# Two-layer hybrid trunk: gated causal mixer, shared key/value projection, blockwise attention

A Trainium2 kernel in Tile, and a series of changes to it. Each change is traced through the code, then its result is given.

The kernel normalises and modulates the input, runs a gated layer over eight heads, projects shared keys and values, and runs a sixteen-head attention layer with its output projection. Weights stream in and are split into a high and a low F32R part, and most products are three matmuls into PSUM; some projections use a seven-product scheme in `proj_s`. The PSUM pools `psP` (5 tiles) and `psA` (3 tiles) each hold one-bank tiles, and the Scalar and Vector engines evacuate them. Side work such as modulation sums, residuals and saves is hooked into the projection loops through the `at` dictionaries, keyed by loop index. Tile draws the semaphores and slot waits from the accesses in code order.

## The inputs

The reference program's inputs, by name, type and shape:

~~~text
x: float32 [1, 512, 2048]
c: float32 [1, 2048]
ada_w: float32 [2, 2048, 6144]
ada_b: float32 [2, 6144]
g_pre: float32 [2, 2048]
g_post: float32 [2, 2048]
a_w_in: float32 [1, 2048, 16400]
a_conv_w: float32 [1, 4, 4096]
a_conv_b: float32 [1, 4096]
a_gate_b: float32 [1, 16]
a_g_head: float32 [1, 4096]
a_w_out: float32 [1, 4096, 2048]
kv_ada_w: float32 [2048, 4096]
kv_ada_b: float32 [4096]
kv_g: float32 [2048]
kv_w: float32 [2048, 4096]
b_w_in: float32 [1, 2048, 4096]
b_rel: float32 [1, 16, 257]
b_w_out: float32 [1, 2048, 2048]
~~~

## The kernel

This version passes the check below. Parts that the changes do not touch are left out, as marked.

~~~python
from contextlib import ExitStack
import numpy as np
import concourse.bass as bass
import concourse.tile as tile
from concourse import mybir
from concourse._compat import with_exitstack
F32 = mybir.dt.float32
F32R = mybir.dt.float32r
AF = mybir.ActivationFunctionType
ALU = mybir.AluOpType
AX = mybir.AxisListType
P = 128
D = 2048
S = 512
KT = D // P
NH = 8
DK = 256
DV = 512
INNER = 4096
V0 = 4096
O0 = V0 + INNER
Z0 = O0 + INNER
G0 = Z0 + INNER
BH = 16
EPS = 1e-6
NEG = -1.0e30
REL = 257
EXTW = 640
AHEAD = 300
PAIRS = [(0, 1), (2, 3)]
BLOCKS = [(0, 2), (2, 6), (6, 10), (10, 14), (14, 16)]
FIRST = 4
HALF_KV = 8
QUARTERS = 12
AHEAD_ALL = False
KEY_PAIRS = [6, 7, 8, 8, 8, 8, 8, 8]
HEAD_PAIRS = 6
ATT_PAIRS = 8
UNITS = KT // 2
def unit_order(f):
    return [*range(f, f + 1), 0, *range(f + 1, UNITS), *range(1, f)] if f < UNITS else [*range(UNITS)]
# ... lines 42 to 55 left out
    def add(mat, kts, col):
        out.append((mat, [([(k, col, 512) for k in kts], False)]))
    def tile_b(mat, col, k0=0, k1=KT):
        for k in range(k0, k1, 2):
            add(mat, [k, k + 1], col)
# ... lines 61 to 95 left out
def out_steps(k0):
    if k0 == 0:
        return [(None, g) for g in range(4)]
    return [(None, g) for g in range(3)] + [(0, 3), (1, 3)]
CB = 0
KVB = CB + 96
GPRE = KVB + 32
GPOST = GPRE + 32
KVG = GPOST + 32
CW = KVG + 16
CBIAS = CW + 128
GHEAD = CBIAS + 32
GB = GHEAD + 32
NCOL = GB + 2
@with_exitstack
def hybrid_trunk(ctx, tc, xT, xN, c, adaT, cols, wst, wg, ext, kc, out):
    nc = tc.nc
    order = stream()
    const = ctx.enter_context(tc.tile_pool(name="const", bufs=1))
    dram = ctx.enter_context(tc.tile_pool(name="scr", bufs=1, space=bass.MemoryType.DRAM))
    xp = ctx.enter_context(tc.tile_pool(name="xp", bufs=KT))
    psP = ctx.enter_context(tc.tile_pool(name="psP", bufs=5, space=bass.MemoryType.PSUM))
    psA = ctx.enter_context(tc.tile_pool(name="psA", bufs=3, space=bass.MemoryType.PSUM))
    def pool(name, bufs=1, **kw):
        return tc.tile_pool(name=name, bufs=bufs, reuse_waits="tile", **kw)
    wp = ctx.enter_context(tc.tile_pool(name="wp", bufs=3))
    ysc = dram.tile([NH, P, 4, S], F32, name="ysc")
    vrow = [dram.tile([4, P, S], F32, name=f"vrow{h}") for h in range(NH)]
    scd = dram.tile([D], F32, name="scd")
    gsc = dram.tile([2, NH, S], F32, name="gsc")
    xsc = dram.tile([4, P, D], F32, name="xsc")
    nsc = [[dram.tile([P, S], F32, name=f"nsc{i}_{k}") for k in range(KT // 2)] for i in range(2)]
    ggd = dram.tile([2, KT, P], F32, name="ggd")
    bsc = dram.tile([BH, P, EXTW], F32, name="bsc")
    ksc = [dram.tile([P, 2, S], F32, name=f"ksc{i}") for i in range(BH // 2)]
    vsc = [dram.tile([4, P, S], F32, name=f"vsc{g}") for g in range(4)]
    y2c = [dram.tile([P, 2, S], F32, name=f"y2c{i}") for i in range(BH // 2)]
    cl = const.tile([P, NCOL], F32, name="cl")
    kcs = const.tile([P, 144], F32, name="kcs")
    cst = const.tile([P, 4], F32, name="cst")
    mod = const.tile([P, 128], F32, name="mod")
    amul = const.tile([P, 3 * KT], F32, name="amul")
    ggate = const.tile([P, 2 * KT], F32, name="ggate")
    ssq = const.tile([P, 16], F32, name="ssq")
    rsn = const.tile([P, 4], F32, name="rsn")
    ssum = const.tile([P, S], F32, name="ssum")
    aT = const.tile([P, 4, NH], F32, name="aT")
# ... lines 143 to 147 left out
    def col(i):
        return cl[:, i : i + 1]
    wpos = [0, 0, 0]
    def split(hi, lo, src):
        cast = nc.scalar.copy(hi, src)
        nc.vector.tensor_tensor(lo, src, hi.bitcast(F32), op=ALU.subtract)
        return cast
# ... lines 155 to 159 left out
    def rawtile(name):
        return wp.tile([P, 1024], F32, tag="raw", name=name, bufs=3)
    def load():
# ... lines 163 to 169 left out
        if sevens:
            t = wsp[0].tile([P, 1024], F32, tag="ws", name=f"ws{i}", bufs=2)
# ... lines 172 to 182 left out
    def stage():
# ... lines 184 to 188 left out
        with tc.high_priority(ahead[0]):
            if u == 0:
                load()
            hi = wp.tile([P, 1024], F32R, tag="hi", name=f"wh{i}_{u}")
            lo = wp.tile([P, 1024], F32R, tag="lo", name=f"wl{i}_{u}")
# ... lines 194 to 212 left out
    def mm(ps, a, b, start, stop):
        nc.tensor.matmul(ps, a, b, start=start, stop=stop)
    def mm3(ps, ah, al, bh, bl, start, stop):
        mm(ps, ah, bh, start, False)
        mm(ps, ah, bl, False, False)
        mm(ps, al, bh, False, stop)
    def proj_v(mat, k, n, pss, first, last):
        hi, lo = wpiece(mat)
        for m, ps in enumerate(pss):
            t = slice(m * P, (m + 1) * P)
            for j in range(n):
                w = slice(j * 512, (j + 1) * 512)
                mm3(ps, h1[k + j][:, 0, t], h1[k + j][:, 1, t], hi[:, w], lo[:, w], k + j == first, k + j == last)
    def proj_b(mat, xs, pss, ms=range(4), kts=KT, at={}, late=0):
        held = []
        for k0 in range(0, kts, 2):
            if k0 in at:
                at[k0]()
            held.append((k0, *wpiece(mat)))
            if k0 >= kts - 2 * late and k0 < kts - 2:
                continue
            for group in [[pm] for pm in zip(pss, ms)] if k0 == kts - 2 else [list(zip(pss, ms))]:
                for ka, hi, lo in held:
                    for j in range(2):
                        k = ka + j
                        x = xs(k) if callable(xs) else xs[k]
                        w = slice(j * 512, (j + 1) * 512)
                        for ps, m in group:
                            t = slice(m * P, (m + 1) * P)
                            mm3(ps, x[:, 0, t], x[:, 1, t], hi[:, w], lo[:, w], k == 0, k == kts - 1)
            held.clear()
    def proj_s(mat, xs, ss, f, z1, z2, name, at={}):
        h0, h1_ = slice(0, 256), slice(256, 512)
        D, C, A, B = [newp(f"ps_{n}{name}") for n in "dcab"]
        begun = set()
        def acc(hi, lo, ps, cols, b, x, last=False):
            start = id(ps) not in begun
            begun.add(id(ps))
            w = slice(b * P, (b + 1) * P)
            mm3(ps[:, cols], hi[:, w], lo[:, w], x[:, 0, :], x[:, 1, :], start, last)
        def plain(k, hi, lo, halves=(0, 1)):
            for t in halves:
                for j in range(2):
                    acc(hi, lo, (A, B)[t], slice(0, S), 2 * j + t, xs[2 * k + j])
        def seven(k):
            s, x0, x1 = ss[k], xs[2 * k], xs[2 * k + 1]
            d = [(D, h0, 0, x0[:, :, h0]), (D, h1_, 5, s[1])]
            c = [(C, h0, 4, s[2]), (C, h1_, 3, s[0])]
            a = [(A, h0, 2, x1[:, :, h0]), (A, h1_, 6, x1[:, :, h1_])]
            return d, c, a, [(B, h0, 1, s[3])]
        order_ = unit_order(f)
        first = 0
        if f < UNITS:
            for n in range(2):
                if n in at:
                    at[n]()
            p, w = wpiece(mat), wpiece(mat)
            d, c, a, b = seven(0)
            plain(f, *p, (0,))
            for step in a + d + c:
                acc(*w, *step)
            plain(f, *p, (1,))
            acc(*w, *b[0])
            first = 2
        for i in range(first, UNITS):
            k = order_[i]
            if i in at:
                at[i]()
            w = wpiece(mat)
            if k >= f:
                plain(k, *w)
                continue
            d, c, a, b = seven(k)
            end = i == UNITS - 1
            steps = d + c + a + b if end or i == 0 else [d[0], a[0], b[0], d[1], c[0], c[1], a[1]]
            for step in steps:
                acc(*w, *step, end and (step[0] is B or step[1] is h1_))
        with tc.high_priority(AHEAD):
            nc.scalar.copy(z1[:, 0, :], D[:, h0])
            nc.vector.tensor_tensor(z2[:, 1, :], z1[:, 0, :], D[:, h1_], op=ALU.subtract)
            nc.vector.tensor_tensor(z1[:, 1, :], z2[:, 1, :], C[:, h0], op=ALU.add)
            nc.vector.tensor_tensor(z2[:, 0, :], C[:, h1_], z2[:, 1, :], op=ALU.subtract)
            nc.vector.tensor_tensor(z2[:, 1, :], C[:, h1_], z1[:, 1, :], op=ALU.subtract)
            nc.vector.tensor_tensor(z1, z1, A.rearrange("p (a t) -> p a t", a=2), op=ALU.add)
            if f < UNITS:
                nc.vector.tensor_tensor(z2, z2, B.rearrange("p (a t) -> p a t", a=2), op=ALU.add)
            else:
                nc.vector.tensor_tensor(z2[:, 0, :], z2[:, 0, :], B[:, h0], op=ALU.add)
    def half_sums(raw, pl, tag, name, bufs):
        a11, a12, a21, a22 = (raw[:, i // 2, i % 2, :] for i in range(4))
        nc.vector.tensor_tensor(a11, a11, a21, op=ALU.subtract)
        nc.vector.tensor_tensor(a21, a21, a22, op=ALU.subtract)
        nc.vector.tensor_tensor(a22, a22, a11, op=ALU.add)
        nc.vector.tensor_tensor(a12, a12, a22, op=ALU.subtract)
        out = []
        for h in range(2):
            s = pl.tile([P, 2, S], F32R, tag=tag, name=f"{name}_{h}", bufs=bufs)
            split(s[:, 0, :], s[:, 1, :], raw[:, h].rearrange("p a t -> p (a t)"))
            out.append(s)
        return out[1][:, :, :256], out[1][:, :, 256:], out[0][:, :, :256], out[0][:, :, 256:]
    def three_sums(raw, pl, name, bufs):
        a11, a12, a21, a22 = (raw[:, i // 2, i % 2, :] for i in range(4))
        nc.vector.tensor_tensor(a11, a11, a21, op=ALU.subtract)
        nc.vector.tensor_tensor(a22, a22, a11, op=ALU.add)
        nc.vector.tensor_tensor(a12, a12, a22, op=ALU.subtract)
        s3 = pl.tile([P, 2, 256], F32R, tag="s3", name=f"{name}_3", bufs=bufs)
        split(s3[:, 0, :], s3[:, 1, :], a11)
        s = pl.tile([P, 2, S], F32R, tag="s42", name=f"{name}_42", bufs=bufs)
        split(s[:, 0, :].rearrange("p (a t) -> p a t", a=2), s[:, 1, :].rearrange("p (a t) -> p a t", a=2), raw[:, :, 1, :])
        return [None, s[:, :, 256:], s3, s[:, :, :256]]
    def newp(name):
        return psP.tile([P, S], F32, tag="p", name=name)
    def newa(name):
        return psA.tile([P, S], F32, tag="a", name=name)
# ... lines 327 to 334 left out
    scB = ap_.tile([P, D], F32, name="scB")
# ... lines 336 to 339 left out
    ADA_BUFS = 3
    ones_f = sp.tile([P, P], F32, name="ones_f")
    nc.vector.memset(ones_f, 1.0)
    def ada_load(i, j, p, n, pin=lambda ins: ins):
        at = p.tile([P, D // 2], F32, tag="ada", name=f"ada{i}_{j}", bufs=n)
        pin(nc.sync.dma_start(at, adaT[i, :, j * D // 2 : (j + 1) * D // 2]))
        return i, j, at
    def ada_sum(i, j, at, pin=lambda ins: ins):
        pin(nc.vector.tensor_tensor_reduce(
            at, at, scB[:, j * D // 2 : (j + 1) * D // 2], 1.0, mod[:, i : i + 1] if j else col(CB + i),
            ALU.mult, ALU.add, mod[:, i : i + 1]
        ))
    def amul_col(slot, scale_i, g_i):
        nc.vector.scalar_tensor_tensor(
            amul[:, slot : slot + 1], mod[:, scale_i : scale_i + 1], one_c, col(g_i), op0=ALU.add, op1=ALU.mult
        )
    def ada_start(k):
        return [ada_load(k, j, sp, 3) for j in range(2)] + [ada_load(KT + k, j, ap_, ADA_BUFS) for j in range(2)]
    pin = tc.keep_in_program_order
    crow = [tp.tile([P, S], F32, tag="t", name=f"crow{i}")[0:1] for i in range(4)]
# ... lines 360 to 363 left out
    for q in range(4):
        t = sp.tile([P, 4, S], F32, name=f"xt{q}")
# ... lines 366 to 379 left out
    def token_sums(x, first, last):
        for m in range(4):
            mm(pss[:, m : m + 1], x[:, m * P : (m + 1) * P], ones_f[:, 0:1], first and m == 0, last and m == 3)
    for q in range(4):
        pair = []
        for i in range(2):
            sq = xp.tile([P, 2, S], F32, tag="x", name=f"xsq{q}_{i}")
# ... lines 387 to 395 left out
    rc = sp.tile([P, 4], F32, name="rc")
# ... lines 397 to 401 left out
    for m in range(4):
        dg = tp.tile([P, S], F32, tag="t", name=f"dg{m}")[:, :P]
# ... lines 404 to 410 left out
    va = [[vp.tile([P, S], F32, name=f"va{h}_{m}") for m in range(4)] for h in range(1, FIRST)]
    def rows_input(k):
# ... lines 413 to 416 left out
        ht = xp.tile([P, 2, S], F32R, tag="x", name=f"h1_{k}")
        tmp = tp.tile([P, S], F32, tag="t", name=f"h1t_{k}")
        modulated(xt[k], rstd0 if k else psr, amul[:, k : k + 1], mod[:, k : k + 1], ht[:, 0, :], ht[:, 1, :], tmp)
        h1.append(ht)
    def keep_rows(h, m, ps):
        v = tp.tile([P, S], F32, tag="t", name=f"vk{h}_{m}")
# ... lines 423 to 448 left out
    wsp.append(ctx.enter_context(tc.tile_pool(name="wsp", bufs=2, reuse_waits="tile")))
# ... lines 450 to 453 left out
    graw = tp.tile([P, KT, 16], F32, tag="t", name="graw")
    gw = hp.tile([P, KT, 32], F32R, name="gw")
    nc.sync.dma_start(graw, wg)
    split(gw[:, :, 0:16], gw[:, :, 16:32], graw)
    def gates():
# ... lines 459 to 462 left out
        g32 = tp.tile([P, S], F32, tag="t", name="g32")
# ... lines 464 to 467 left out
        f, u, w = (hp.tile([P, S], F32, name=f"gate_{t}")[:8] for t in "fuw")
# ... lines 469 to 480 left out
        on = tp.tile([P, S], F32, tag="t", name="gate_one")[:8]
# ... lines 482 to 489 left out
        nc.sync.dma_start(gsc[1], w)
    def gates_turned():
        pt = newa("ps_at")
        for j in range(4):
            nc.tensor.transpose(pt[:, j * 8 : j * 8 + 8], ssum[:8, j * P : (j + 1) * P], ident[:8, :8])
        nc.vector.tensor_copy(aT.rearrange("p a b -> p (a b)"), pt[:, :32])
    def conv(ps, ch, name):
        acc = tp.tile([P, S], F32, tag="t", name=f"cv_{name}")
# ... lines 498 to 503 left out
        t = hp.tile([P, 2, S], F32R, tag="qk", name=f"qk_{name}", bufs=4)
        split(t[:, 0, :], t[:, 1, :], acc)
        return t
    def sums(ps, x, name):
        t = hp.tile([P, 2, S], F32R, tag="qk", name=f"sp_{name}", bufs=4)
# ... lines 509 to 514 left out
    def background(n):
        for a in loaded:
            ada_sum(*a, tc.keep_in_program_order)
        loaded.clear()
        for b, (i, j) in enumerate(pending[:n]):
            p, bufs = (ap_, ADA_BUFS) if b < ADA_BUFS else (bp, 1)
            loaded.append(ada_load(i, j, p, bufs, tc.keep_in_program_order))
        del pending[:n]
    heads_end = 96 + HALF_KV + QUARTERS
    late_cols = [*range(heads_end, 128)], [*range(48, 64)], [*range(64, 80)]
# ... lines 525 to 528 left out
    def late_part(parts, w, sc, tile=None):
        for j, i, t in begun:
            tc.keep_in_program_order(nc.vector.tensor_tensor_reduce(
                t, t, sch[1], 1.0, mod[:, i : i + 1] if j else col(CB + i), ALU.mult, ALU.add, mod[:, i : i + 1]
            ))
        begun.clear()
        if not parts or tile is None:
            return
        j, i = parts.pop(0)
# ... lines 538 to 540 left out
        t = tile([P, w], F32, tag="al", name=f"al{w}_{j}_{i}")
        tc.keep_in_program_order(nc.sync.dma_start(t, adaT[i, :, j * w : (j + 1) * w]))
        begun.append((j, i, t))
    def late_half(tile=None):
        late_part(halves, D // 2, scp.tile, tile)
    def add_at(at, more):
        for k, f in more.items():
            at[k] = f if k not in at else lambda f=f, g=at[k]: (g(), f())
    def gates_out(layer, a=0, b=KT):
        gg = ggate[:, layer * KT + a : layer * KT + b]
        c0 = 48 * layer + 2 * KT
        g0 = GPOST + layer * KT
        nc.vector.tensor_tensor(gg, mod[:, c0 + a : c0 + b], cl[:, g0 + a : g0 + b], op=ALU.mult)
        ps = newa(f"ps_gg{layer}_{a}")
        nc.tensor.transpose(ps[: b - a, :P], gg, ident)
        row = tp.tile([P, S], F32, tag="t", name=f"gg{layer}_{a}")[: b - a, :P]
        nc.scalar.copy(row, ps[: b - a, :P])
        nc.gpsimd.dma_start(ggd[layer, a:b], row)
    h1s = []
    def head_sums():
        k = len(summed)
        if k == HEAD_PAIRS:
            return
        x0, x1 = h1[2 * k : 2 * k + 2]
        r0, r1 = (hr.tile([P, S], F32, tag="r", name=f"h1r{k}_{i}") for i in range(2))
        for r, x in ((r0, x0), (r1, x1)):
            nc.vector.tensor_tensor(r, x[:, 0, :].bitcast(F32), x[:, 1, :].bitcast(F32), op=ALU.add)
        a, b = slice(0, 256), slice(256, 512)
        nc.vector.tensor_tensor(r0[:, a], r0[:, a], r0[:, b], op=ALU.subtract)
        nc.vector.tensor_tensor(r0[:, b], r0[:, b], r1[:, b], op=ALU.subtract)
        nc.vector.tensor_tensor(r1[:, b], r1[:, b], r0[:, a], op=ALU.add)
        nc.vector.tensor_tensor(r1[:, a], r1[:, a], r1[:, b], op=ALU.subtract)
        summed.append((r0, r1))
    summed = []
    def head_splits():
        k = len(h1s)
        if k == len(summed):
            return
        r0, r1 = summed[k]
        x0 = h1[2 * k]
        a, b = slice(0, 256), slice(256, 512)
        t = hq.tile([P, 2, 768], F32R, name=f"h1s{k}")
        split(t[:, 0, :512], t[:, 1, :512], r0)
        split(t[:, 0, 512:], t[:, 1, 512:], r1[:, b])
        split(x0[:, 0, b], x0[:, 1, b], r1[:, a])
        h1s.append((t[:, :, 256:512], t[:, :, 512:], t[:, :, :256], x0[:, :, b]))
    def pair(c, name, at={}):
        z1, z2 = (acp.tile([P, 2, 256], F32, tag="so", name=f"{name}_{i}", bufs=6) for i in range(2))
        proj_s("a_w_in", h1, h1s, HEAD_PAIRS, z1, z2, name, at)
        return [z.rearrange("p a t -> p (a t)") for z in (z1, z2)]
    def scores(h, j, qk, pr, nm, nmd, tot):
        n = S - P * j
        t0 = min(P * j, 256)
        ps = newa(f"ps_s{h}_{j}")
        for kk in range(2):
            q, k = qk[kk], qk[2 + kk]
# ... lines 597 to 599 left out
        e = tp.tile([P, S], F32, tag="t", name=f"e{h}_{j}")
# ... lines 601 to 604 left out
        if j < 3:
            nc.vector.scalar_tensor_tensor(e[:, :n], psn, DK**-0.5, e[:, :n], op0=ALU.mult, op1=ALU.mult)
            t = hp.tile([P, 2, n], F32R, tag=f"p{j}", name=f"p{h}_{j}")
            split(t[:, 0, :], t[:, 1, :], e[:, :n])
        else:
            t = hp.tile([P, n], F32, tag=f"p{j}", name=f"p{h}_{j}")
            nc.vector.scalar_tensor_tensor(t, psn, DK**-0.5, e[:, :n], op0=ALU.mult, op1=ALU.mult)
        pr.append(t)
        if j == 0:
            tot.append(e)
# ... lines 615 to 618 left out
    for h in range(FIRST, NH):
        at = {k: lambda k=k: background((3, 2)[k // 2 % 2]) for k in range(0, KT, 2)}
        if h == FIRST:
            add_at(at, {2: gates})
        if h == FIRST + 1:
            add_at(at, {0: gates_turned})
        if h == NH - 1:
            at = {k: lambda: (head_splits(), head_sums()) for k in range(2, KT, 2)}
        pv = [newp(f"ps_v{h}_{m}") for m in range(4)]
        proj_b("a_w_in", lambda k: h1[k], pv, at=at)
        with tc.high_priority(AHEAD):
            for m in range(4):
# ... lines 631 to 633 left out
        if h == NH - 2:
            while loaded or pending:
                background(3)
            gates_out(0)
            mst.close()
            hrst = ExitStack()
            hr = hrst.enter_context(pool("hr", bufs=4, side="right"))
    head_splits()
    head_sums()
    head_splits()
    assert len(h1s) == HEAD_PAIRS
    hrst.close()
    hst = ExitStack()
    acp = hst.enter_context(pool("acc"))
    hp = hst.enter_context(pool("head"))
    ones_r = hp.tile([P, P], F32R, name="ones_r")
    nc.vector.memset(ones_r.bitcast(F32), 1.0)
    maskd = hp.tile([P, P], F32, name="maskd")
    nc.sync.dma_start(maskd, kc[:, 144:272])
    def quarter():
        late_part(quarters, S, lp1.tile, lp2.tile)
    lp1, lp2 = hst.enter_context(pool("lsc")), hst.enter_context(pool("lal", bufs=2))
    for h in range(NH):
# ... lines 657 to 660 left out
        for i in (0, 2):
            zs = pair((i // 2) * (V0 // 2) + h * DK, f"zq{h}_{i}", {4: quarter})
            qk += [conv(zs[j], chs[i + j], f"{h}_{i + j}") for j in range(2)]
        nm = hp.tile([P, S], F32, tag="nm", name=f"nm{h}")
        em = ssum
        nmd = hp.tile([P, 4, P], F32, tag="nmd", name=f"nmd{h}")
        nc.sync.dma_start(nm, gsc[0, h].partition_broadcast(P))
        nc.sync.dma_start(em, gsc[1, h].partition_broadcast(P))
        nc.gpsimd.tensor_tensor(
            nmd, nm.rearrange("p (a b) -> p a b", a=4), maskd.unsqueeze(1).to_broadcast([P, 4, P]), op=ALU.add
        )
        pr, tot, v = [], [], []
        def rows_back(m):
            if m == 3:
                t = hp.tile([P, S], F32, tag="v3", name=f"v{h}_{m}")
                nc.sync.dma_start(t, vrow[h][m])
            else:
                raw = tp.tile([P, S], F32, tag="t", name=f"vr{h}_{m}")
                nc.sync.dma_start(raw, vrow[h][m])
                t = hp.tile([P, 2, S], F32R, tag="qk", name=f"v{h}_{m}", bufs=4)
                split(t[:, 0, :], t[:, 1, :], raw)
            v.append(t)
        score = [lambda j=j: scores(h, j, qk, pr, nm, nmd, tot) for j in range(4)]
        fetch = [lambda m=m: rows_back(m) for m in range(4)]
        hooks = [{6: score[0]}, {1: score[1], 4: score[2], 7: score[3]}, {1: fetch[0], 3: fetch[1], 5: fetch[2], 7: fetch[3]}, {}]
        so = []
        for i in range(4):
            add_at(hooks[i], {k: quarter for k in ((4,), (4,), (), (2, 5))[i]})
            o, sz = pair(O0 + h * DV + i * P, f"zo{h}_{i}", hooks[i])
            nc.scalar.activation(o, o, AF.Sigmoid)
            nc.scalar.activation(sz, sz, AF.Silu)
            nc.vector.tensor_tensor(o, o, sz, op=ALU.mult)
            so.append(o)
        tot = tot[0]
        den = newa(f"ps_d{h}")
        sums(den, tot, f"d{h}")
        dd = tp.tile([P, S], F32, tag="t", name=f"dd{h}")
# ... lines 698 to 700 left out
        sqs = hp.tile([P, S], F32, tag="nmd", name=f"sqs{h}")
        for i in range(4):
            d = slice(i * P, (i + 1) * P)
            ps = newa(f"ps_n{h}_{i}")
            for j in range(3):
                mm3(ps[:, P * j :], v[j][:, 0, d], v[j][:, 1, d], pr[j][:, 0, :], pr[j][:, 1, :], j == 0, False)
            mm(ps[:, 384:], v[3][:, d], pr[3], False, True)
            if i == 0:
                nc.scalar.activation(sqs, ps, AF.Square)
            else:
                sq = tp.tile([P, S], F32, tag="t", name=f"sq{h}_{i}")
                nc.scalar.activation(sq, ps, AF.Square)
                nc.vector.tensor_tensor(sqs, sqs, sq, op=ALU.add)
            nc.vector.scalar_tensor_tensor(so[i], ps, col(GHEAD + 4 * h + i), so[i], op0=ALU.mult, op1=ALU.mult)
        ps = newa(f"ps_q{h}")
        sums(ps, sqs, f"q{h}")
        nc.vector.scalar_tensor_tensor(dd, ps, 1.0 / DV, dd, op0=ALU.mult, op1=ALU.add)
# ... lines 718 to 723 left out
    def amul_cols(a, m, g):
        nc.vector.scalar_tensor_tensor(
            amul[:, a : a + KT], mod[:, m : m + KT], one_c, cl[:, g : g + KT], op0=ALU.add, op1=ALU.mult
        )
    quarter()
    assert not quarters
    hst.close()
    phA.close()
# ... lines 732 to 734 left out
    nst = ExitStack()
    np_ = nst.enter_context(pool("turn", bufs=6, side="right"))
    rst = [ExitStack(), ExitStack()]
    rp = [rst[i].enter_context(pool(f"rp{i}", side="right")) for i in (1, 0)][::-1]
# ... lines 739 to 741 left out
    def y_tile(k):
        while len(ys) <= k:
            h, q = divmod(len(ys), 4)
            with tc.high_priority(AHEAD):
                raw = yp.tile([P, 2, S], F32, tag="yr", name=f"yr{h}_{q}", bufs=2)
                nc.gpsimd.dma_start(raw, ysc[h, :, q : q + 2, :])
                for i in range(2):
                    t = xp.tile([P, 2, S], F32R, tag="x", name=f"y{h}_{q + i}")
# ... lines 750 to 752 left out
    def y_half():
        late_half(lambda *a, **kw: yp.tile(*a, **kw, bufs=3))
    gb = ssum
    def gate_row(layer, g):
        nc.gpsimd.dma_start(gb, ggd[layer, 4 * g : 4 * g + 4, :].rearrange("k p -> (k p)").partition_broadcast(P))
    def evac(ps, m, g, dst):
        nc.vector.tensor_tensor(dst, ps, gb, op=ALU.mult)
        nc.scalar.activation(newa(f"sqy{m}_{g}"), ps, AF.Square, accum_out=ssq[:, 4 * m + g : 4 * m + g + 1])
# ... lines 761 to 767 left out
    def residual_rows(m):
        homes = [[(tp, "f", 2)] * 2, [(np_, "xr", 2)] * 2, [(yp, "al", 3)] * 2, [(yp, "al", 3), (np_, "xr", 2)]][m]
        xrs[m] = [p.tile([P, 2 * S], F32, tag=tag, name=f"xr{m}_{i}", bufs=n) for i, (p, tag, n) in enumerate(homes)]
        for i in range(2):
            at = 4 * m + 1 + m // 2
            nc.vector.tensor_copy(xrs[m][i][:, 0:1], ssq[:, at : at + 1])
            nc.gpsimd.dma_start(xrs[m][i], xN[m, :, 2 * i * S : 2 * (i + 1) * S])
    def residual(m):
        rs = row_rstd(m)
        for i in range(2):
            d = slice(2 * i * S, 2 * (i + 1) * S)
            y = yr[m][:, d]
            nc.vector.scalar_tensor_tensor(y, y, rs, xrs[m][i], op0=ALU.mult, op1=ALU.add)
            for g in (2 * i, 2 * i + 1):
                nc.scalar.activation(newa(f"sqx{m}_{g}"), yt[m][g], AF.Square, accum_out=ssq[:, 4 * m + g : 4 * m + g + 1])
        row_rstd(m)
    def save(m):
        for i in range(2):
            d = slice(2 * i * S, 2 * (i + 1) * S)
            tc.keep_in_program_order(nc.sync.dma_start(xsc[m, :, d], yr[m][:, d]))
    def key_input(k, tmp, t):
        shift, a = mod[:, 96 + k : 97 + k], amul[:, KT + k : KT + k + 1]
        if len(hkv) <= k:
            hkv.append(xp.tile([P, 2, S], F32R, tag="x", name=f"hkv{k}"))
# ... lines 792 to 799 left out
    def turned(pair, gs):
        ms = PAIRS[pair]
        t = slice(2 * P * pair, 2 * P * (pair + 1))
        for g in gs:
            xn = []
            for i, m in enumerate(ms):
                n = np_.tile([P, S], F32, tag="n", name=f"xn{m}_{g}")
                nc.vector.tensor_scalar(n, yt[m][g], rsn[:, m : m + 1], None, op0=ALU.mult)
                xn.append(n)
            for kk in range(2):
                k = 4 * g + 2 * kk
                ps = newa(f"ps_x{pair}_{k}")
                for j in range(2):
                    for i in range(2):
                        c0 = (2 * j + i) * P
                        nc.tensor.transpose(
                            ps[:, c0 : c0 + P], xn[i][:, (2 * kk + j) * P : (2 * kk + j + 1) * P], ident
                        )
                keep = np_.tile([P, 2, 2 * P], F32, tag="n", name=f"xk{pair}_{k}")
                nc.scalar.copy(keep.rearrange("p a t -> p (a t)"), ps)
                nc.sync.dma_start(nsc[pair][k // 2].rearrange("p (a t) -> p a t", a=2), keep)
                for j in range(2):
                    key_input(k + j, ps[:, j * 2 * P : (j + 1) * 2 * P], t)
    def kept(k):
        tmp = tp.tile([P, 2, 2, 2 * P], F32, tag="f", name=f"xt{k}", bufs=2)
# ... lines 825 to 828 left out
    yr = [rp[m // 2].tile([P, D], F32, name=f"y{m}") for m in range(4)]
    yt = [[yr[m][:, g * S : (g + 1) * S] for g in range(4)] for m in range(4)]
    def rows(k0, g, ms, at):
        ps = [newp(f"ps_y{k0}_{g}_{m}") for m in ms]
        proj_b("a_w_out", lambda k: y_tile(k0 + k), ps, ms=ms, at=at)
        with tc.high_priority(AHEAD):
            for p, m in zip(ps, ms):
                if k0 == 0:
                    nc.scalar.copy(yt[m][g], p)
                else:
                    y = yt[m][g]
                    nc.vector.tensor_tensor(y, y, p, op=ALU.add)
                    nc.scalar.activation(newa(f"sqy{m}_{g}"), y, AF.Square, accum_out=ssq[:, 4 * m + g : 4 * m + g + 1])
                    nc.vector.tensor_tensor(y, y, gb, op=ALU.mult)
    step = [0]
    def first_half():
        n, step[0] = step[0], step[0] + 1
        y_half()
        if n % 8 in (2, 5, 7) and n // 8 not in (0, 4):
            y_half()
    for g in range(4):
        rows(0, g, range(4), {k: first_half for k in range(0, KT, 2)})
    for pair, g in out_steps(KT):
        gate_row(0, g)
        at = {}
        if pair is None:
            at = {k: first_half for k in range(0, KT, 2)}
            if g == 2:
                add_at(at, {4: lambda: residual_rows(0), 8: lambda: residual_rows(1)})
        elif pair == 0:
            late_half()
            amul_cols(KT, 96 + KT, KVG)
            at = {4: lambda: residual_rows(2)}
        else:
            at = {0: lambda: residual(0), 2: lambda: residual(1), 4: lambda: residual_rows(3)}
            at |= {10 + 2 * i: lambda i=i: turned(0, [i]) for i in range(3)}
        rows(KT, g, range(4) if pair is None else PAIRS[pair], at)
    def values(g, ms, at={}):
        pv = [newp(f"ps_kv{g}_{m}") for m in ms]
        proj_b("kv_w", hkv, pv, ms=ms, at=at)
        for i, (p, m) in enumerate(zip(pv, ms)):
            if g < 2:
                v = tp.tile([P, S], F32, tag="t", name=f"v{g}_{m}")
            else:
                if i % 2 == 0:
                    z = zp.tile([P, 2, S], F32, tag="z", name=f"v{g}_{m}")
# ... lines 875 to 878 left out
    def fetch_rows():
        k = len(hs) + len(h2s) + len(fetched)
        if k < KT // 2 + ATT_PAIRS:
            fetched.append(kept(k % (KT // 2)))
    def input_sums(n=1):
        for _ in range(n):
            late = len(hs) == KT // 2
            k = len(h2s) if late else len(hs)
            while len(fetched) < 2:
                n0 = len(fetched)
                fetch_rows()
                if len(fetched) == n0:
                    break
            raw = fetched.pop(0)
# ... lines 893 to 898 left out
                h2s.append(three_sums(raw, kq, f"h2s{k}", ATT_PAIRS))
            else:
                hs.append(half_sums(raw, kp, "k", f"hs{k}", KT))
    residual(2)
    residual(3)
    for pair, ms in enumerate(PAIRS):
        for g in range(2):
            turn = {}
            if pair == 0 and g == 0:
                turn = {0: lambda: turned(0, [3]), 4: lambda: save(0), 10: lambda: save(1)}
            elif pair == 0:
                turn = {2 + 4 * i: lambda i=i: turned(1, [i]) for i in range(4)}
                add_at(turn, {4: lambda: save(2), 12: lambda: save(3)})
            if pair:
                turn = {k: input_sums for k in (2, 6, 12)}
            values(g, ms, turn)
        if pair == 0:
            yst.close()
# ... lines 917 to 920 left out
            kp = kst.enter_context(pool("kp", bufs=KT))
    summer[0] = nc.gpsimd
    zst = ExitStack()
    zp = zst.enter_context(pool("zp", bufs=2, side="right"))
    alp = zst.enter_context(pool("late", bufs=1, side="right"))
    for i in range(KT // 2):
        z = zp.tile([P, 4, 256], F32, tag="z", name=f"zk{i}")
        ready = len(hs)
        at = {4: input_sums} if ready < KT // 2 else {}
        if i < 7:
            add_at(at, {k: lambda: late_half(alp.tile) for k in ((2, 6) if i < 4 else (2, 4, 6))})
        assert ready == KEY_PAIRS[i]
        proj_s("kv_w", hkv, hs, ready, z[:, 0:2, :], z[:, 2:4, :], f"k{i}", at)
        nc.sync.dma_start(ksc[i].rearrange("p a t -> p (a t)"), z.rearrange("p a t -> p (a t)"))
    kst.close()
    late_half()
    assert not halves, len(halves)
    amul_cols(2 * KT, 48 + KT, GPRE + KT)
    ast = ExitStack()
    kq = ast.enter_context(pool("kq"))
    for g in range(2, 4):
        n = -(-ATT_PAIRS // 2)
        ks = [k for k in range((g - 2) * n, min((g - 1) * n, ATT_PAIRS))]
        values(g, range(4), {2 + 4 * i: input_sums for i, k in enumerate(ks)})
    h2 = []
    for k in range(0, KT, 2):
        raw = kept(k // 2)
        for i in range(2):
            c = k + i
            h2.append(xp.tile([P, 2, S], F32R, tag="x", name=f"h2_{c}"))
# ... lines 951 to 965 left out
    def fetch(h):
        t = at.tile([P, 2, S], F32, tag="kv", name=f"kv{h}", bufs=3)
# ... lines 968 to 972 left out
    def queries(h, mid):
        if h < BH - 1:
            fetch(h + 1)
        z = at.tile([P, 4, 256], F32, tag="z", name=f"z{h}", bufs=2)
# ... lines 977 to 979 left out
        q = at.tile([P, 2, 384], F32R, tag="q", name=f"q{h}")
# ... lines 981 to 983 left out
        k = at.tile([P, 2, S], F32R, tag="kk", name=f"k{h}")
        split(k[:, 0, :], k[:, 1, :], kv[h][:, 0, :])
        bias = at.tile([P, S], F32, tag="b", name=f"bias{h}")
        b0 = bsc[h]
        nc.sync.dma_start(bias, bass.AP(b0.tensor, b0.offset + P - 1, [[EXTW - 1, P], [1, S]]))
        nc.vector.memset(bias[:64, 448:512], NEG)
        return (qz[:, :P], q, k, bias), sz
    def weights(h, q0, q, k, bias):
        mx = at.tile([P, 12], F32, tag="mx", name=f"mx{h}", bufs=2)
        pr, pss = [], [None] * 4
        both = newa(f"ps_s{h}_0")
        for i in (0, 2, 1, 3):
            n = P * (i + 1)
            ps = both[:, :P] if i == 0 else both[:, P:] if i == 2 else newa(f"ps_s{h}_{i}")[:, :n]
            if i == 0:
                mm(ps, q0, kv[h][:, 0, :P], True, True)
            else:
                t = slice(P * (i - 1), P * i)
                mm3(ps, q[:, 0, t], q[:, 1, t], k[:, 0, :n], k[:, 1, :n], True, True)
            pss[i] = ps
        for i in range(4):
            n = P * (i + 1)
            s = at.tile([P, n], F32, tag=f"s{i}", name=f"s{h}_{i}")
            m, l, r = (mx[:, 3 * i + j : 3 * i + j + 1] for j in range(3))
            nc.vector.tensor_tensor_reduce(s, pss[i], bias[:, S - n :], -1.0, 3e38, ALU.add, ALU.min, m)
            nc.scalar.activation(s, s, AF.Exp, bias=m, scale=-1.0, accum_out=l)
            nc.vector.reciprocal(r, l)
            nc.vector.tensor_scalar(s, s, r, None, op0=ALU.mult)
            pr.append(s)
        return pr
    def flipped(h, pr):
        pts, pss = [], [newa(f"ps_t{h}_{j}") for j in range(3)]
        pss = [pss[0], pss[1], pss[2], pss[2][:, 256:]]
        for j in range(4):
            for i in range(j, 4):
                nc.tensor.transpose(pss[j][:, P * (i - j) : P * (i - j + 1)], pr[i][:, P * j : P * (j + 1)], ident)
        for j in range(4):
            n = S - P * j
            ps = pss[j]
            if j < 3:
                t = at.tile([P, 2, n], F32R, tag=f"pt{j}", name=f"pt{h}_{j}")
                split(t[:, 0, :], t[:, 1, :], ps[:, :n])
            else:
                t = at.tile([P, n], F32, tag=f"pt{j}", name=f"pt{h}_{j}")
                nc.scalar.copy(t, ps[:, :n])
            pts.append(t)
        v = at.tile([P, 2, 384], F32R, tag="vv", name=f"vv{h}")
        split(v[:, 0, :], v[:, 1, :], kv[h][:, 1, :384])
        return pts, v
    def mixed(h, pts, v, sz):
        ps = newa(f"ps_o{h}")
        for j in range(3):
            d = slice(P * j, P * (j + 1))
            mm3(ps[:, P * j :], v[:, 0, d], v[:, 1, d], pts[j][:, 0, :], pts[j][:, 1, :], j == 0, False)
        mm(ps[:, 384:], kv[h][:, 1, 384:], pts[3], False, True)
        nc.vector.tensor_tensor(sz, ps, sz, op=ALU.mult)
        nc.sync.dma_start(y2c[h // 2][:, h % 2, :], sz)
    qs, ptv, szs = {}, {}, {}
    def attend(h, pr):
        if h > 1:
            mixed(h - 2, *ptv.pop(h - 2), szs.pop(h - 2))
        if 0 < h <= BH:
            pr.extend(weights(h - 1, *qs.pop(h - 1)))
    for h in range(BH):
        pr = []
        qs[h], szs[h] = queries(h, lambda: attend(h, pr))
        if h:
            ptv[h - 1] = flipped(h - 1, pr)
    ast.close()
    ost = ExitStack()
# ... lines 1054 to 1056 left out
    scB = gp.tile([P, D], F32, name="scG")
    nc.sync.dma_start(scB, scd.partition_broadcast(P))
    yo = [[] for _ in range(4)]
    x2 = []
    def last_rows():
        tail.close()
        op.append(ost.enter_context(pool("op1", bufs=8)))
        rp = ost.enter_context(pool("x2", bufs=8))
        for m in range(4):
            t = [rp.tile([P, 2, S], F32, tag="x2", name=f"x2_{m}_{i}") for i in range(2)]
            for i in range(2):
                nc.sync.dma_start(t[i], xsc[m, :, 2 * i * S : 2 * (i + 1) * S].rearrange("p (a t) -> p a t", a=2))
            x2.append([t[g // 2][:, g % 2, :] for g in range(4)])
    pr = []
    def turn_last():
        ptv[BH - 1] = flipped(BH - 1, pr)
    ending = {2: lambda: attend(BH, pr), 6: turn_last, 8: lambda: attend(BH + 1, None)}
    y2 = []
    def y2_tile(k):
        while len(y2) <= k:
            i = len(y2)
            raw = wsp[0].tile([P, 2, S], F32, tag="ws", name=f"y2r{i}", bufs=2)
            nc.sync.dma_start(raw, y2c[i // 2])
            for j in range(2):
                t = xp.tile([P, 2, S], F32R, tag="x", name=f"y2_{i + j}")
# ... lines 1082 to 1084 left out
    def finish(m):
        rs = row_rstd(m)
        for g in range(4):
            y = yo[m][g]
            nc.vector.scalar_tensor_tensor(y, y, rs, x2[m][g], op0=ALU.mult, op1=ALU.add)
            nc.sync.dma_start(out[m, :, g * S : (g + 1) * S], y)
    left = {g: [(80 + 4 * g + i, j) for i in range(4) for j in range(2)] for g in range(4)}
    held = []
    def last_gates(g, n):
        for i, j, at in held:
            nc.vector.tensor_tensor_reduce(
                at, at, scB[:, j * D // 2 : (j + 1) * D // 2], 1.0, mod[:, i : i + 1] if j else col(CB + i),
                ALU.mult, ALU.add, mod[:, i : i + 1]
            )
        held.clear()
        for i, j in left[g][:n]:
            held.append(ada_load(i, j, gp, 2))
        del left[g][:n]
    for g in range(4):
        for pair in [range(4)] if g < 3 else PAIRS:
            ps = [newp(f"ps_y1_{g}_{m}") for m in pair]
            hooks = {4: lambda: finish(0), 6: lambda: finish(1)} if pair == PAIRS[1] else {} if g else dict(ending)
            if g < 2:
                add_at(hooks, {k: lambda g=g: last_gates(g, 2) for k in range(0, 8, 2)})
                add_at(hooks, {8: lambda g=g: last_gates(g, 0), 10: lambda g=g: gates_out(1, 4 * g, 4 * g + 4)})
            if g == 1:
                add_at(hooks, {k: lambda: last_gates(2, 2) for k in range(10, 16, 2)})
            if g == 2:
                last_gates(2, 2)
                add_at(hooks, {2: lambda: last_gates(2, 0)} | {k: lambda: last_gates(3, 2) for k in range(4, 12, 2)})
                add_at(hooks, {6: lambda: gates_out(1, 8, 12)})
                add_at(hooks, {12: lambda: last_gates(3, 0), 14: lambda: gates_out(1, 12, 16)})
            proj_b("b_w_out", y2_tile, ps, ms=pair, at=hooks, late=3 if pair == PAIRS[1] else 0)
            if pair != PAIRS[1]:
                gate_row(1, g)
            with tc.high_priority(AHEAD):
                for p, m in zip(ps, pair):
                    yo[m].append(op[g // 2].tile([P, S], F32, tag="o", name=f"yo{m}_{g}"))
                    evac(p, m, g, yo[m][g])
        if g == 0:
            last_rows()
    finish(2)
    finish(3)
    assert wpos[0] == len(order) and not staged
    ost.close()
def layouts(x, c, ada_w, ada_b, g_pre, g_post, a_w_in, a_conv_w, a_conv_b, a_gate_b, a_g_head,
            a_w_out, kv_ada_w, kv_ada_b, kv_g, kv_w, b_w_in, b_rel, b_w_out):
    f = np.float32
    def cc(v):
        return np.asarray(v).reshape(-1, P).T
    xT = np.ascontiguousarray(x[0].T.reshape(4, 4, P, S).transpose(0, 2, 1, 3))
    xN = np.ascontiguousarray(x[0].reshape(4, P, D))
    adaT = np.concatenate([ada_w[0].T, ada_w[1].T, kv_ada_w.T], 0).reshape(128, P, D)
    gb = np.zeros((P, 2), f)
    gb[:8] = np.asarray(a_gate_b)[0].reshape(2, 8).T
    cols = np.concatenate(
        [cc(ada_b), cc(kv_ada_b), cc(g_pre), cc(g_post), cc(kv_g), cc(a_conv_w[0]), cc(a_conv_b[0]), cc(a_g_head[0]), gb], 1
    )
    assert cols.shape == (P, NCOL)
    mats = {"a_w_in": a_w_in[0], "a_w_out": a_w_out[0], "kv_w": kv_w, "b_w_in": b_w_in[0], "b_w_out": b_w_out[0]}
    order = stream()
    wst = np.concatenate(
        [
            np.concatenate([mats[mat][k * P : (k + 1) * P, c0 : c0 + n] for bs, _ in units for k, c0, n in bs], 1).ravel()
            for mat, units in order
        ]
    )
    wg = np.ascontiguousarray(a_w_in[0][:, G0:].reshape(KT, P, 16).transpose(1, 0, 2))
    rel = b_rel[0]
    u = np.clip(384 + (P - 1) - np.arange(EXTW), -128, 128) + 128
    ext = np.ascontiguousarray(rel[:, u])
    kc = np.zeros((P, 272), f)
    kc[:, :128] = np.eye(P)
    i = np.arange(P)
    kc[:32, 128:144] = np.tile(np.eye(16), (2, 1))
    kc[:, 144:272] = np.where(i[None, :] >= i[:, None], 0.0, NEG)
    return {
        "xT": xT, "xN": xN, "c": np.ascontiguousarray(c[0]), "adaT": np.ascontiguousarray(adaT), "cols": np.ascontiguousarray(cols),
        "wst": wst, "wg": wg, "ext": ext, "kc": kc,
    }
def kernel(**inputs):
# ... lines 1166 to 1169 left out
    for name, a in layouts(**{k: np.asarray(v) for k, v in inputs.items()}).items():
        arrays[f"in_{name}"] = a
        args.append(nc.dram_tensor(f"in_{name}", a.shape, mybir.dt.from_np(a.dtype), kind="ExternalInput").ap())
    args.append(nc.dram_tensor("out", (4, P, D), F32, kind="ExternalOutput").ap())
# ... lines 1174 to 1178 left out
~~~

## The check

Each version is built for the chip and then run in the instruction-level simulator with its race detector on. The run must end, and the outputs must be finite and agree with the reference within bounds. A version can fail by a data race (a PSUM bank conflict among them), a semaphore race, a deadlock, NaN or inf, wrong values, a read of memory that it has not written, or a refusal by the build. The simulator fills memory that was never written with NaN and refuses most reads of bytes that still belong to an earlier tile. Tile gives a tile its slot at its first write; tiles of one tag take their slots in the order in which the code first writes them, while other ready work may be reordered; a deadlock over slots is found when the kernel is built.

## Change 1, to the kernel above

~~~diff
--- before.py
+++ after.py
@@ -1012,14 +1012,12 @@
             pr.append(s)
         return pr
     def flipped(h, pr):
-        pts, pss = [], [newa(f"ps_t{h}_{j}") for j in range(3)]
-        pss = [pss[0], pss[1], pss[2], pss[2][:, 256:]]
-        for j in range(4):
-            for i in range(j, 4):
-                nc.tensor.transpose(pss[j][:, P * (i - j) : P * (i - j + 1)], pr[i][:, P * j : P * (j + 1)], ident)
+        pts = []
         for j in range(4):
             n = S - P * j
-            ps = pss[j]
+            ps = newa(f"ps_t{h}_{j}")
+            for i in range(j, 4):
+                nc.tensor.transpose(ps[:, P * (i - j) : P * (i - j + 1)], pr[i][:, P * j : P * (j + 1)], ident)
             if j < 3:
                 t = at.tile([P, 2, n], F32R, tag=f"pt{j}", name=f"pt{h}_{j}")
                 split(t[:, 0, :], t[:, 1, :], ps[:, :n])
@@ -1100,20 +1098,22 @@
         for i, j in left[g][:n]:
             held.append(ada_load(i, j, gp, 2))
         del left[g][:n]
+    def gates_end(g):
+        last_gates(g, 0)
+        gates_out(1, 4 * g, 4 * g + 4)
     for g in range(4):
         for pair in [range(4)] if g < 3 else PAIRS:
             ps = [newp(f"ps_y1_{g}_{m}") for m in pair]
             hooks = {4: lambda: finish(0), 6: lambda: finish(1)} if pair == PAIRS[1] else {} if g else dict(ending)
             if g < 2:
                 add_at(hooks, {k: lambda g=g: last_gates(g, 2) for k in range(0, 8, 2)})
-                add_at(hooks, {8: lambda g=g: last_gates(g, 0), 10: lambda g=g: gates_out(1, 4 * g, 4 * g + 4)})
+                add_at(hooks, {8: lambda g=g: gates_end(g)})
             if g == 1:
                 add_at(hooks, {k: lambda: last_gates(2, 2) for k in range(10, 16, 2)})
             if g == 2:
                 last_gates(2, 2)
-                add_at(hooks, {2: lambda: last_gates(2, 0)} | {k: lambda: last_gates(3, 2) for k in range(4, 12, 2)})
-                add_at(hooks, {6: lambda: gates_out(1, 8, 12)})
-                add_at(hooks, {12: lambda: last_gates(3, 0), 14: lambda: gates_out(1, 12, 16)})
+                add_at(hooks, {2: lambda: gates_end(2)} | {k: lambda: last_gates(3, 2) for k in range(4, 12, 2)})
+                add_at(hooks, {12: lambda: gates_end(3)})
             proj_b("b_w_out", y2_tile, ps, ms=pair, at=hooks, late=3 if pair == PAIRS[1] else 0)
             if pair != PAIRS[1]:
                 gate_row(1, g)
~~~

The change gives each of the four transposed blocks in `flipped` its own `newa` tile, evacuated before the next block, and merges the last `last_gates` call with `gates_out` into `gates_end`. Two things are to be checked: whether `ps_t{h}_3` can take a `psA` slot that earlier readers release, and whether every `mod` column of group `g` is summed before `gates_end` multiplies it.

`psA` has 3 buffers, and `newa` makes `[P, S]` F32 tiles of 2 KiB a partition, one bank each. Block `j` gets 4 - j transposes of 128 columns, and `split` or `nc.scalar.copy` reads exactly those `n` columns, in code order before the next block's first transpose. `ps_t{h}_3` is the fourth first write, so it takes a slot whose readers, the split of `ps_t{h}_0`, already stand in front of it. That split needs `pr` from `weights(h)` and the `pt0` slot, last read by `mixed(h - 1)`, which `attend(h + 1)` calls before `weights(h)`. None of these waits on block 3, so no circle closes.

`left[g]` holds 8 pieces, and each `last_gates` call sums `held` before it loads. For `g` 0 and 1, hooks 0, 2, 4, 6 load 8, and hook 8 sums the last two inside `gates_end`. For `g` 2, six load in the previous projection, two in the direct call, and hook 2 sums those. For `g` 3, hooks 4 to 10 load 8 and hook 12 sums the rest. Columns 80 + 4g to 83 + 4g are complete before `gates_out` multiplies them.

Verdict: it passes the check.

Result: the version passed the check.

## Change 2, to the kernel above

~~~diff
--- before.py
+++ after.py
@@ -623,7 +623,7 @@
         if h == FIRST + 1:
             add_at(at, {0: gates_turned})
         if h == NH - 1:
-            at = {k: lambda: (head_splits(), head_sums()) for k in range(2, KT, 2)}
+            at = {k: lambda: (head_splits(), head_sums()) for k in range(4, KT, 2)}
         pv = [newp(f"ps_v{h}_{m}") for m in range(4)]
         proj_b("a_w_in", lambda k: h1[k], pv, at=at)
         with tc.high_priority(AHEAD):
@@ -844,7 +844,7 @@
     def first_half():
         n, step[0] = step[0], step[0] + 1
         y_half()
-        if n % 8 in (2, 5, 7) and n // 8 not in (0, 4):
+        if n % 2 and n // 8 not in (0, 4):
             y_half()
     for g in range(4):
         rows(0, g, range(4), {k: first_half for k in range(0, KT, 2)})
@@ -899,13 +899,12 @@
                 h2s.append(three_sums(raw, kq, f"h2s{k}", ATT_PAIRS))
             else:
                 hs.append(half_sums(raw, kp, "k", f"hs{k}", KT))
-    residual(2)
-    residual(3)
     for pair, ms in enumerate(PAIRS):
         for g in range(2):
             turn = {}
             if pair == 0 and g == 0:
-                turn = {0: lambda: turned(0, [3]), 4: lambda: save(0), 10: lambda: save(1)}
+                turn = {0: lambda: turned(0, [3]), 2: lambda: residual(2), 5: lambda: residual(3)}
+                add_at(turn, {8: lambda: save(0), 12: lambda: save(1)})
             elif pair == 0:
                 turn = {2 + 4 * i: lambda i=i: turned(1, [i]) for i in range(4)}
                 add_at(turn, {4: lambda: save(2), 12: lambda: save(3)})
@@ -928,7 +927,7 @@
         ready = len(hs)
         at = {4: input_sums} if ready < KT // 2 else {}
         if i < 7:
-            add_at(at, {k: lambda: late_half(alp.tile) for k in ((2, 6) if i < 4 else (2, 4, 6))})
+            add_at(at, {k: lambda: late_half(alp.tile) for k in (3, 5)})
         assert ready == KEY_PAIRS[i]
         proj_s("kv_w", hkv, hs, ready, z[:, 0:2, :], z[:, 2:4, :], f"k{i}", at)
         nc.sync.dma_start(ksc[i].rearrange("p a t -> p (a t)"), z.rearrange("p a t -> p (a t)"))
@@ -1057,15 +1056,14 @@
     scB = gp.tile([P, D], F32, name="scG")
     nc.sync.dma_start(scB, scd.partition_broadcast(P))
     yo = [[] for _ in range(4)]
-    x2 = []
+    x2, x2t = [], []
     def last_rows():
         tail.close()
         op.append(ost.enter_context(pool("op1", bufs=8)))
         rp = ost.enter_context(pool("x2", bufs=8))
         for m in range(4):
             t = [rp.tile([P, 2, S], F32, tag="x2", name=f"x2_{m}_{i}") for i in range(2)]
-            for i in range(2):
-                nc.sync.dma_start(t[i], xsc[m, :, 2 * i * S : 2 * (i + 1) * S].rearrange("p (a t) -> p a t", a=2))
+            x2t.append(t)
             x2.append([t[g // 2][:, g % 2, :] for g in range(4)])
     pr = []
     def turn_last():
@@ -1088,32 +1086,35 @@
             y = yo[m][g]
             nc.vector.scalar_tensor_tensor(y, y, rs, x2[m][g], op0=ALU.mult, op1=ALU.add)
             nc.sync.dma_start(out[m, :, g * S : (g + 1) * S], y)
-    left = {g: [(80 + 4 * g + i, j) for i in range(4) for j in range(2)] for g in range(4)}
+    left = [(80 + i, j) for i in range(KT) for j in range(2)]
     held = []
-    def last_gates(g, n):
+    def last_gates(n):
         for i, j, at in held:
             nc.vector.tensor_tensor_reduce(
                 at, at, scB[:, j * D // 2 : (j + 1) * D // 2], 1.0, mod[:, i : i + 1] if j else col(CB + i),
                 ALU.mult, ALU.add, mod[:, i : i + 1]
             )
         held.clear()
-        for i, j in left[g][:n]:
+        for i, j in left[:n]:
             held.append(ada_load(i, j, gp, 2))
-        del left[g][:n]
+        del left[:n]
+    def last_x(i):
+        m, i = divmod(i, 2)
+        tc.keep_in_program_order(
+            nc.sync.dma_start(x2t[m][i], xsc[m, :, 2 * i * S : 2 * (i + 1) * S].rearrange("p (a t) -> p a t", a=2))
+        )
+    units = [2, 1, 2, 1, 2, 1, 1, 1] + [1, 1, 1, 2, 1, 1, 1, 1] + [1, 1, 1, 1, 0, 1, 1, 1] + [2, 2, 1, 0, 0, 0, 0, 0]
+    paced = [{2 * u: lambda n=n: last_gates(n) for u, n in enumerate(units[8 * g : 8 * g + 8])} for g in range(4)]
+    for g, k in ((0, 12), (1, 10), (2, 10), (3, 8)):
+        add_at(paced[g], {k: lambda g=g: gates_out(1, 4 * g, 4 * g + 4)})
+    for i in range(8):
+        add_at(paced[2 if i < 6 else 3], {2 * i + 4 if i < 6 else 2 * i - 2: lambda i=i: last_x(i)})
     for g in range(4):
         for pair in [range(4)] if g < 3 else PAIRS:
             ps = [newp(f"ps_y1_{g}_{m}") for m in pair]
             hooks = {4: lambda: finish(0), 6: lambda: finish(1)} if pair == PAIRS[1] else {} if g else dict(ending)
-            if g < 2:
-                add_at(hooks, {k: lambda g=g: last_gates(g, 2) for k in range(0, 8, 2)})
-                add_at(hooks, {8: lambda g=g: last_gates(g, 0), 10: lambda g=g: gates_out(1, 4 * g, 4 * g + 4)})
-            if g == 1:
-                add_at(hooks, {k: lambda: last_gates(2, 2) for k in range(10, 16, 2)})
-            if g == 2:
-                last_gates(2, 2)
-                add_at(hooks, {2: lambda: last_gates(2, 0)} | {k: lambda: last_gates(3, 2) for k in range(4, 12, 2)})
-                add_at(hooks, {6: lambda: gates_out(1, 8, 12)})
-                add_at(hooks, {12: lambda: last_gates(3, 0), 14: lambda: gates_out(1, 12, 16)})
+            if pair != PAIRS[1]:
+                add_at(hooks, paced[g])
             proj_b("b_w_out", y2_tile, ps, ms=pair, at=hooks, late=3 if pair == PAIRS[1] else 0)
             if pair != PAIRS[1]:
                 gate_row(1, g)
@@ -1125,7 +1126,7 @@
             last_rows()
     finish(2)
     finish(3)
-    assert wpos[0] == len(order) and not staged
+    assert wpos[0] == len(order) and not staged and not left and not held
     ost.close()
 def layouts(x, c, ada_w, ada_b, g_pre, g_post, a_w_in, a_conv_w, a_conv_b, a_gate_b, a_g_head,
             a_w_out, kv_ada_w, kv_ada_b, kv_g, kv_w, b_w_in, b_rel, b_w_out):
~~~

The change moves `residual(2)` and `residual(3)` into hooks of the first `values` call, and re-paces the head sums, late halves, last gates and `x2` loads. Two things are to be checked: whether `residual(2)` and `residual(3)` both run before `turned(1, [i])`, `save(2)` and `save(3)` use their rows, and whether `units` completes each group's `mod` columns before its `gates_out`.

`turn` holds `residual(2)` under key 2 and `residual(3)` under key 5. `values` hands it to `proj_b` as `at`, which walks `for k0 in range(0, kts, 2)` and tests `if k0 in at`. `k0` takes 0, 2, 4 up to 14, so key 2 is met and key 5 never is. The other new odd keys, 3 and 5 for `late_half`, go to `proj_s`, whose `i` advances by one.

So `residual(3)` is dropped, and with it its closing `row_rstd(3)`. The other caller of `row_rstd(3)` is `finish(3)`, after the last projection. In the second `values` call, hook 2 runs `turned(1, [0])` with `ms` = (2, 3): its first `tensor_scalar` takes `rsn[:, 2:3]`, its second takes `rsn[:, 3:4]`. No printed line writes `rsn`, so column 3 is left to `row_rstd(3)`; it has not been written, and the read comes before hook 12 reaches `save(3)` with an unfinished row.

`units` holds: 9, 17, 24 and 32 pieces are summed at the four `gates_out` hooks, where 8, 16, 24 and 32 are needed. The version reads an unwritten `rsn` column.

Verdict: it reads memory that it has not written, or goes out of bounds.

Result: the version read memory that it had not written, or went out of bounds.

~~~text
RuntimeError: Attempt to read data for sbuf tensor rsn_129 (id: 13) accessed memory that's uninitialized
~~~

## Change 3, to the kernel above

~~~diff
--- before.py
+++ after.py
@@ -623,7 +623,7 @@
         if h == FIRST + 1:
             add_at(at, {0: gates_turned})
         if h == NH - 1:
-            at = {k: lambda: (head_splits(), head_sums()) for k in range(2, KT, 2)}
+            at = {k: lambda: (head_splits(), head_sums()) for k in range(4, KT, 2)}
         pv = [newp(f"ps_v{h}_{m}") for m in range(4)]
         proj_b("a_w_in", lambda k: h1[k], pv, at=at)
         with tc.high_priority(AHEAD):
@@ -844,7 +844,7 @@
     def first_half():
         n, step[0] = step[0], step[0] + 1
         y_half()
-        if n % 8 in (2, 5, 7) and n // 8 not in (0, 4):
+        if n % 2 and n // 8 not in (0, 4):
             y_half()
     for g in range(4):
         rows(0, g, range(4), {k: first_half for k in range(0, KT, 2)})
@@ -928,7 +928,7 @@
         ready = len(hs)
         at = {4: input_sums} if ready < KT // 2 else {}
         if i < 7:
-            add_at(at, {k: lambda: late_half(alp.tile) for k in ((2, 6) if i < 4 else (2, 4, 6))})
+            add_at(at, {k: lambda: late_half(alp.tile) for k in (3, 5)})
         assert ready == KEY_PAIRS[i]
         proj_s("kv_w", hkv, hs, ready, z[:, 0:2, :], z[:, 2:4, :], f"k{i}", at)
         nc.sync.dma_start(ksc[i].rearrange("p a t -> p (a t)"), z.rearrange("p a t -> p (a t)"))
@@ -1057,15 +1057,14 @@
     scB = gp.tile([P, D], F32, name="scG")
     nc.sync.dma_start(scB, scd.partition_broadcast(P))
     yo = [[] for _ in range(4)]
-    x2 = []
+    x2, x2t = [], []
     def last_rows():
         tail.close()
         op.append(ost.enter_context(pool("op1", bufs=8)))
         rp = ost.enter_context(pool("x2", bufs=8))
         for m in range(4):
             t = [rp.tile([P, 2, S], F32, tag="x2", name=f"x2_{m}_{i}") for i in range(2)]
-            for i in range(2):
-                nc.sync.dma_start(t[i], xsc[m, :, 2 * i * S : 2 * (i + 1) * S].rearrange("p (a t) -> p a t", a=2))
+            x2t.append(t)
             x2.append([t[g // 2][:, g % 2, :] for g in range(4)])
     pr = []
     def turn_last():
@@ -1088,32 +1087,35 @@
             y = yo[m][g]
             nc.vector.scalar_tensor_tensor(y, y, rs, x2[m][g], op0=ALU.mult, op1=ALU.add)
             nc.sync.dma_start(out[m, :, g * S : (g + 1) * S], y)
-    left = {g: [(80 + 4 * g + i, j) for i in range(4) for j in range(2)] for g in range(4)}
+    left = [(80 + i, j) for i in range(KT) for j in range(2)]
     held = []
-    def last_gates(g, n):
+    def last_gates(n):
         for i, j, at in held:
             nc.vector.tensor_tensor_reduce(
                 at, at, scB[:, j * D // 2 : (j + 1) * D // 2], 1.0, mod[:, i : i + 1] if j else col(CB + i),
                 ALU.mult, ALU.add, mod[:, i : i + 1]
             )
         held.clear()
-        for i, j in left[g][:n]:
+        for i, j in left[:n]:
             held.append(ada_load(i, j, gp, 2))
-        del left[g][:n]
+        del left[:n]
+    def last_x(i):
+        m, i = divmod(i, 2)
+        tc.keep_in_program_order(
+            nc.sync.dma_start(x2t[m][i], xsc[m, :, 2 * i * S : 2 * (i + 1) * S].rearrange("p (a t) -> p a t", a=2))
+        )
+    units = [2, 1, 2, 1, 2, 1, 1, 1] + [1, 1, 1, 2, 1, 1, 1, 1] + [1, 1, 1, 1, 0, 1, 1, 1] + [2, 2, 1, 0, 0, 0, 0, 0]
+    paced = [{2 * u: lambda n=n: last_gates(n) for u, n in enumerate(units[8 * g : 8 * g + 8])} for g in range(4)]
+    for g, k in ((0, 12), (1, 10), (2, 10), (3, 8)):
+        add_at(paced[g], {k: lambda g=g: gates_out(1, 4 * g, 4 * g + 4)})
+    for i in range(8):
+        add_at(paced[2 if i < 6 else 3], {2 * i + 4 if i < 6 else 2 * i - 2: lambda i=i: last_x(i)})
     for g in range(4):
         for pair in [range(4)] if g < 3 else PAIRS:
             ps = [newp(f"ps_y1_{g}_{m}") for m in pair]
             hooks = {4: lambda: finish(0), 6: lambda: finish(1)} if pair == PAIRS[1] else {} if g else dict(ending)
-            if g < 2:
-                add_at(hooks, {k: lambda g=g: last_gates(g, 2) for k in range(0, 8, 2)})
-                add_at(hooks, {8: lambda g=g: last_gates(g, 0), 10: lambda g=g: gates_out(1, 4 * g, 4 * g + 4)})
-            if g == 1:
-                add_at(hooks, {k: lambda: last_gates(2, 2) for k in range(10, 16, 2)})
-            if g == 2:
-                last_gates(2, 2)
-                add_at(hooks, {2: lambda: last_gates(2, 0)} | {k: lambda: last_gates(3, 2) for k in range(4, 12, 2)})
-                add_at(hooks, {6: lambda: gates_out(1, 8, 12)})
-                add_at(hooks, {12: lambda: last_gates(3, 0), 14: lambda: gates_out(1, 12, 16)})
+            if pair != PAIRS[1]:
+                add_at(hooks, paced[g])
             proj_b("b_w_out", y2_tile, ps, ms=pair, at=hooks, late=3 if pair == PAIRS[1] else 0)
             if pair != PAIRS[1]:
                 gate_row(1, g)
@@ -1125,7 +1127,7 @@
             last_rows()
     finish(2)
     finish(3)
-    assert wpos[0] == len(order) and not staged
+    assert wpos[0] == len(order) and not staged and not left and not held
     ost.close()
 def layouts(x, c, ada_w, ada_b, g_pre, g_post, a_w_in, a_conv_w, a_conv_b, a_gate_b, a_g_head,
             a_w_out, kv_ada_w, kv_ada_b, kv_g, kv_w, b_w_in, b_rel, b_w_out):
~~~

The change starts the head sums one hook later, re-paces the late halves, and spreads the last gate loads and the `x2` loads over the hooks of the final projection. Two things are to be checked: whether `units` has each group's `mod` columns summed before its `gates_out`, and whether the new `late_half` calls empty `halves` before `amul_cols` reads the columns.

`left` holds 32 pieces, 8 per group, and `last_gates(n)` sums `held` before it loads `n`. Loads run to 11, 20, 27 and 32 after the four rows of `units`. `add_at` puts `gates_out` behind the `last_gates` of its hook, so the sums at hooks 12, 10, 10 and 8 cover 9, 17, 24 and 32 pieces, against 8, 16, 24 and 32 needed. At most two pieces are held, which fits the 2 `ada` buffers. The eight `last_x` loads sit in `paced[2]` and in the first pair of `g` 3, before `finish(0)`.

The kernel above makes 56 + 15 late calls in `first_half` and 17 in the key loop, 88, and its `assert not halves` holds. Here they are 56 + 20 and 7 × 2, 90, in the same pop order. Extras at `n % 8` of 1, 3, 5, 7 against 2, 5, 7 mean that no hook has begun fewer pieces. Keys 3 and 5 are both visited by `proj_s`. Head hooks 4 to 14 make six sums and five splits, and the first `head_splits()` behind the loop makes the sixth. Surplus calls return at `if not parts`, and each begun piece is summed by the next call, so `amul_cols` reads complete columns.

Verdict: it passes the check.

Result: the version passed the check.

## Change 4, on top of change 3

~~~diff
--- before.py
+++ after.py
@@ -899,13 +899,12 @@
                 h2s.append(three_sums(raw, kq, f"h2s{k}", ATT_PAIRS))
             else:
                 hs.append(half_sums(raw, kp, "k", f"hs{k}", KT))
-    residual(2)
-    residual(3)
     for pair, ms in enumerate(PAIRS):
         for g in range(2):
             turn = {}
             if pair == 0 and g == 0:
-                turn = {0: lambda: turned(0, [3]), 4: lambda: save(0), 10: lambda: save(1)}
+                turn = {0: lambda: turned(0, [3]), 2: lambda: residual(2), 4: lambda: residual(3)}
+                add_at(turn, {8: lambda: save(0), 12: lambda: save(1)})
             elif pair == 0:
                 turn = {2 + 4 * i: lambda i=i: turned(1, [i]) for i in range(4)}
                 add_at(turn, {4: lambda: save(2), 12: lambda: save(3)})
~~~

The change moves `residual(2)` and `residual(3)` from before the `values` loop into hooks of its first call, and shifts `save(0)` and `save(1)` to later hooks. Two things are to be checked: whether both residuals run before `turned(1, [i])`, `save(2)` and `save(3)` use their rows, and whether `xrs[2]` and `xrs[3]` keep their slots until the residuals have read them.

`turn` for the first `values` call now has the keys 0, 2, 4, 8 and 12, and `proj_b` visits every even `k0` from 0 to 14, so each hook runs once. `residual(2)` and `residual(3)` are traced at 2 and 4. `turned(1, [i])` sits at 2, 6, 10, 14 of the second call, and `save(2)` and `save(3)` at 4 and 12 of it. Both residuals, including the closing `row_rstd(m)`, precede every one of these uses. `turned(0, [3])` at hook 0 and the moved `save(0)` and `save(1)` touch rows 0 and 1, which `residual(0)` and `residual(1)` finished in the last `rows` step.

`residual_rows(2)` takes two `al` tiles of `yp`, and `residual_rows(3)` takes one `al` and one `xr` tile. The three `al` tiles fill the 3 buffers exactly, and the later late halves come from `alp.tile`. The `xr` tile of row 3 reuses a slot that `residual(1)` read at hook 2, before `residual_rows(3)` at hook 4. `yst.close()` follows both `values` calls of pair 0, and `turned` still takes tiles from `np_` in the second of them, so both pools are still open when hooks 2 and 4 read the rows.

Verdict: it passes the check.

Result: the version passed the check.

## Change 5, to the kernel above

~~~diff
--- before.py
+++ after.py
@@ -555,7 +555,7 @@
         nc.tensor.transpose(ps[: b - a, :P], gg, ident)
         row = tp.tile([P, S], F32, tag="t", name=f"gg{layer}_{a}")[: b - a, :P]
         nc.scalar.copy(row, ps[: b - a, :P])
-        nc.gpsimd.dma_start(ggd[layer, a:b], row)
+        nc.sync.dma_start(ggd[layer, a:b], row)
     h1s = []
     def head_sums():
         k = len(summed)
@@ -619,9 +619,9 @@
     for h in range(FIRST, NH):
         at = {k: lambda k=k: background((3, 2)[k // 2 % 2]) for k in range(0, KT, 2)}
         if h == FIRST:
-            add_at(at, {2: gates})
+            add_at(at, {8: gates})
         if h == FIRST + 1:
-            add_at(at, {0: gates_turned})
+            add_at(at, {2: gates_turned})
         if h == NH - 1:
             at = {k: lambda: (head_splits(), head_sums()) for k in range(2, KT, 2)}
         pv = [newp(f"ps_v{h}_{m}") for m in range(4)]
@@ -685,7 +685,7 @@
         hooks = [{6: score[0]}, {1: score[1], 4: score[2], 7: score[3]}, {1: fetch[0], 3: fetch[1], 5: fetch[2], 7: fetch[3]}, {}]
         so = []
         for i in range(4):
-            add_at(hooks[i], {k: quarter for k in ((4,), (4,), (), (2, 5))[i]})
+            add_at(hooks[i], {k: quarter for k in ((4,), (3, 6), (2,), (2, 5))[i]})
             o, sz = pair(O0 + h * DV + i * P, f"zo{h}_{i}", hooks[i])
             nc.scalar.activation(o, o, AF.Sigmoid)
             nc.scalar.activation(sz, sz, AF.Silu)
~~~

The change issues the `ggd` store from the sync queue, runs `gates` and `gates_turned` at later hooks, and adds two `quarter` calls per head. Two things are to be checked: whether `gates` fills `ssum` before `gates_turned` transposes it, with `aT` complete before its first reader, and whether the added `quarter` calls sum each `quarters` piece exactly once into `mod`.

`gates` is hooked at 8 of the projection for `h` = 4, and `gates_turned` at 2 of the one for `h` = 5; `proj_b` visits both even keys. The transposes of `ssum` therefore follow the whole projection in which `gates` runs, and Tile orders reads after writes. `aT` is copied out in that same hook, and no printed line reads it before the head loop. The loop `for h in range(NH)`, with `scores` and the reload of `ssum` as `em`, is traced only afterwards. The `ggd` store changes its queue, yet `gate_row` reads the same `dram` tile, so Tile gives it a wait on the store's completion. On the sync queue the store waits for the copy into `row`, whose `mod` columns come from loads traced before it.

Each head calls `quarter` 2 + 1 + 2 + 1 + 2 = 8 times, 64 in all, and `proj_s` meets the keys 2 to 6. The kernel above empties `quarters` with 48 calls and the closing one. `late_part` sums what is in `begun`, clears it, and takes the next piece with `parts.pop(0)`, so a piece is loaded once and summed once by the following call. Surplus calls return at `if not parts`. Two tiles at most are in use, matching `lal` with `bufs=2`.

Verdict: it passes the check.

Result: the version passed the check.
